# A change to a kernel

A Trainium2 kernel in Tile. Each change is traced through the code before it is run; then its result is given, and at the end why.

## The inputs

From the reference program:

~~~python
D_MODEL = 1024
BATCH = 1
SEQ = 512
DEPTH = 2
N_MIXERS = 3
POOL_WINDOWS = (2, 4, 8, 16)
POOL_GROUPS = len(POOL_WINDOWS)
POOL_GROUP_DIM = D_MODEL // POOL_GROUPS
SGU_CHUNK = 128
SGU_WIDTH = D_MODEL
SGU_HEAD_DIM = 128
SGU_HEADS = SGU_WIDTH // SGU_HEAD_DIM
MLA_HEADS = 16
MLA_Q_LORA = 256
MLA_KV_LORA = 128
MLA_NOPE = 128
MLA_ROPE = 64
MLA_V = 128
ROPE_THETA = 10000.0
Q_BLOCK = 128
D_FF = 4 * D_MODEL
RMS_EPS = 1e-6
LN_EPS = 1e-5
MAX_POS_OFFSET = 4096
N_POOL_LAYERS = len(range(0, DEPTH, N_MIXERS))
N_SGU_LAYERS = len(range(1, DEPTH, N_MIXERS))
N_MLA_LAYERS = len(range(2, DEPTH, N_MIXERS))
DEPTH_2 = 1
HEAD_DIM = 64
D_ATTN = D_MODEL // 2
D_RWKV = D_MODEL - D_ATTN
N_Q_HEADS = D_ATTN // HEAD_DIM
N_KV_HEADS = max(1, N_Q_HEADS // 4)
Q_PER_KV = N_Q_HEADS // N_KV_HEADS
D_KV = N_KV_HEADS * HEAD_DIM
WINDOW = 128
BLOCK = 128
N_BUCKETS = 32
MAX_DISTANCE = 128
N_RWKV_HEADS = D_RWKV // HEAD_DIM
LORA_DECAY = 64
LORA_ICLR = 64
LORA_GATE = 128
def setup_inputs(seed=0):
    out = dict(first_inputs(seed))
    for name, value in second_inputs(seed + 1).items():
        if name != "x":
            out[name + "_2"] = value
    return out
def setup_inputs(seed=0):
    import zlib
    import numpy as np
    out = dict(_drawn_inputs(seed))
    spreads = {}
    factors = {'sgu_ln_g': 2.818,
     'sgu_ln_b': 8.0,
     'norm_mix_post_2': 3.461,
     'norm_ffn_pre_2': 3.413,
     'norm_ffn_post_2': 4.987,
     'sinks_2': 8.0,
     'ln_x_g_2': 4.145,
     'ln_x_b_2': 4.465,
     'conv_b_2': 3.446}
    for name, (base, spread) in spreads.items():
        noise = np.random.default_rng([zlib.crc32(name.encode()), seed]).standard_normal(out[name].shape)
        drawn = base * np.exp(spread * noise) if base else spread * noise
        out[name] = __import__('jax').numpy.asarray(drawn.astype(out[name].dtype))
    for name, factor in factors.items():
        out[name] = (out[name] * factor).astype(out[name].dtype)
    return out
~~~

## The kernel

This version passes the check below. Parts that the changes do not touch are left out, as marked.

~~~python
import math
from contextlib import ExitStack, nullcontext
import concourse.bass as bass
import concourse.tile as tile
from concourse import mybir
F32 = mybir.dt.float32
R32 = mybir.dt.float32r
AF = mybir.ActivationFunctionType
ALU = mybir.AluOpType
AX = mybir.AxisListType
P = 128
T = 512
D = 1024
KD = D // P
HALVES = ((0, T // 2), (T // 2, T))
class Net:
    def __init__(self, tc, ctx, a):
# ... lines 18 to 22 left out
        self.wp = pool("wp", 3)
        self.pool = pool
    def name(self, s):
        self.n += 1
        return f"{s}_{self.n}"
    def psum_pool(self, **tags):
        self.tags = tags
        return self.tc.tile_pool(name=self.name("ps"), bufs=1, space=bass.MemoryType.PSUM)
    def psum(self, tag="mm", bufs=None):
        bufs = self.tags[tag]
        return self.ps.tile([P, T], F32, tag=tag, bufs=bufs, name=self.name("ps"))
    def xs(self, nm):
        return self.xp.tile([P, T], F32, tag="x", bufs=8, name=self.name(nm))
    def split(self, src, hi, lo, eng=None, pin=False):
        self.hi_ins = self.nc.scalar.activation(hi, src, AF.Copy)
        if pin:
            self.tc.keep_in_program_order(self.hi_ins)
        (eng or self.nc.vector).tensor_tensor(out=lo, in0=src, in1=hi.bitcast(F32), op=ALU.subtract)
    def load_w(self, src, a, b, eng=None, pin=False):
        nc = self.nc
        raw = self.wp.tile([P, a, b], F32, tag="raw", bufs=2, name=self.name("raw"))
        nc.sync.dma_start(out=raw, in_=src)
        hi = self.wp.tile([P, a, b], R32, tag="whi", name=self.name("whi"))
# ... lines 46 to 61 stand in the diff
        ins = mm(out, w[0], x[0], start=start, stop=False)
        if pin:
            pin(ins)
        mm(out, w[0], x[1], start=False, stop=False)
        mm(out, w[1], x[0], start=False, stop=stop)
    def by_halves(self, last, then, load=None, n=0, eng=None, at=()):
        units = []
        late = lambda: [load(j, self.nc.gpsimd, j > 1 or eng is not None) for j in range(1, n)]
        r0, r1 = HALVES[0]
        run(last(r0, r1))
        units.append(load(0, eng))
        steps = then(r0, r1)
        free, pin = lambda ins: ins, self.tc.keep_in_program_order
        self.pin_steps = pin if at else free
        if not at:
            run(steps)
            units += late()
        for i, _ in enumerate(last(*HALVES[1], pin if at else None)):
            if i in at:
                next(steps, None)
        if at:
            run(steps)
            units += late()
        self.pin_steps = free
        run(then(*HALVES[1]))
        return units
    def act_pair(self, pool, tag, n=T):
        hi = pool.tile([P, n], R32, tag=tag, name=self.name(tag + "h"))
        lo = pool.tile([P, n], R32, tag=tag, name=self.name(tag + "l"))
        return hi, lo
    def scr(self, n=T, tag="s"):
        return self.sp.tile([P, n], F32, tag=tag, name=self.name(tag))
    def setup(self):
        nc, a, cst = self.nc, self.a, self.cst
        self.ident = cst.tile([P, P], F32, name="ident")
# ... lines 97 to 104 left out
    def load_params(self, rows, key, eng):
        nc = self.nc
        n = sum(ap.shape[0] for _, ap in rows)
        raw = self.sp.tile([P, P], F32, tag="prm", bufs=1, name=f"prm_{key}")
        cols = self.cst.tile([P, n], F32, name=f"pc_{key}")
        at = 0
        where = {}
        for nm, ap in rows:
            eng.dma_start(out=raw[at : at + ap.shape[0], :], in_=ap)
            where[nm] = (at, ap.shape[0])
            at += ap.shape[0]
        ps = self.psum("sm")
        nc.tensor.transpose(ps[:, :n], raw[:n, :], self.ident[:n, :n])
        nc.vector.tensor_copy(cols, ps[:, :n])
        for nm, (o, k) in where.items():
            self.pc[nm] = cols[:, o : o + k]
    def colsum(self, ps, src, r0, r1):
        for b in range(r0 // P, r1 // P):
            self.nc.tensor.matmul(
                ps[:, b : b + 1], src[:, b * P - r0 : (b + 1) * P - r0], self.ones[:, 0:1], start=True, stop=True
# ... lines 125 to 134 left out
        ps = self.psum(tag)
# ... lines 136 to 141 left out
    def sqsum(self, tiles, r0, r1, new=None, eng=None):
        nc = self.nc
        new = new or (lambda: self.scr(r1 - r0))
        acc = new()
        for k, xk in enumerate(tiles):
            dst = acc if k == 0 else new()
# ... lines 148 to 151 left out
    def rms_steps(self, tiles, r0, r1, *how, tag="sm"):
# ... lines 153 to 156 left out
        st = self.psum("ad")
# ... lines 158 to 164 left out
    def ada_load(self, i, col, n, k0, pool, tag, bufs):
        kn = 2048 // n
        raw = pool.tile([P, kn, n], F32, tag=tag, bufs=bufs, name=self.name("ada"))
# ... lines 168 to 170 left out
    def ada_pe(self, ps, part):
        raw, k0, kn, n = part
# ... lines 173 to 175 left out
    def ada_dve(self, acc, part):
        nc = self.nc
        raw, k0, kn, n = part
# ... lines 179 to 186 left out
        ps = self.psum("sm")
        at, todo = 0, []
        for col, n, acc, rows in parts:
# ... lines 190 to 199 left out
    def ada_acc(self, n):
        return self.sp.tile([P, n], F32, tag="adaacc", bufs=3, name=self.name("adaacc"))
    def ada_chunk(self, i, chunk):
        for half in range(2):
# ... lines 204 to 216 left out
    def norm_split1(self, rb, xk, scale, shift, hk, r0=0, r1=T, before=None, last=True):
# ... lines 218 to 224 left out
        hi, lo = hk[0][:, r0:r1], hk[1][:, r0:r1]
# ... lines 226 to 234 left out
    def normer(self, tiles, scale, shift, rms=None):
# ... lines 236 to 246 left out
    def head(self, units, h, after=None):
        pss = [self.psum() for _ in range(2 * len(units))]
        for r0, r1 in HALVES:
# ... lines 250 to 275 left out
    def mlp(self, i, h, g2, extra=iter(()), head=None):
# ... lines 277 to 279 left out
        for g in range(9):
# ... lines 281 to 287 left out
            if pend is not None:
# ... lines 289 to 292 left out
                def put(m, ps, r0, r1):
                    x = self.x[m][:, r0:r1]
                    nc.vector.scalar_tensor_tensor(x, ps[:, 0 : r1 - r0], g2[:, m : m + 1], x, op0=ALU.mult, op1=ALU.add)
# ... lines 296 to 299 left out
    def w2_unit(self, w, g, u, split=True):
# ... lines 301 to 304 left out
    def down(self, pend, put, r0=0, r1=T, pin=None, last=False):
# ... lines 306 to 317 left out
    def first_layer(self):
        nc, a = self.nc, self.a
        with self.tc.tile_pool(name="adp", bufs=1) as adp:
# ... lines 321 to 335 left out
                r = adp.tile([P, T], F32, tag="row", bufs=2, name=self.name("row"))
# ... lines 337 to 343 left out
            rows = [
# ... lines 345 to 351 left out
            xt = [self.wp.tile([P, 2, D], F32, tag=t, bufs=n, name=f"xt{i}") for i, (t, n) in enumerate((("raw", 2), ("raw", 2), ("whi", 3)))]
# ... lines 353 to 362 left out
            xn = [self.wp.tile([P, 2, D], F32, tag="wlo", name=f"xn{i}") for i in range(3)]
# ... lines 364 to 380 left out
            pw = self.wp.tile([P, KD, 256], F32, tag="raw", bufs=2, name="pw")
# ... lines 382 to 397 left out
            pwh = self.wp.tile([P, KD, 256], R32, tag="whi", name="pwh")
            pwl = self.wp.tile([P, KD, 256], R32, tag="wlo", name="pwl")
# ... lines 400 to 427 left out
            w1, pss = [], []
            def part(u):
                if u < 3:
                    w1.append(self.w1_unit(0, u * 256, nc.gpsimd if u < 2 else None))
                cc, ch = 4 * D + u * 256, 3 * D + u * 256
# ... lines 433 to 441 left out
                    r = adp.tile([P, T], F32, tag="row", bufs=2, name=self.name("row"))
# ... lines 443 to 452 left out
            acc, st = self.sqsum(self.x, 0, T), self.psum()
# ... lines 454 to 471 left out
    def load_sgu_spatial(self):
        nc, a = self.nc, self.a
        hi = self.wsp.tile([P, KD, P], R32, name="wshi")
        lo = self.wsp.tile([P, KD, P], R32, name="wslo")
        for q in range(2):
            raw = self.scr().rearrange("p (h s) -> p h s", h=4)
# ... lines 478 to 492 left out
    def sgu_unit(self, q, c, *how):
        src = self.a["sgu_w_in"][0, q * T : (q + 1) * T, c : c + T]
        return self.load_w(src.rearrange("(k p) m -> p k m", p=P), 4, T, *how)
    def sgu(self, h, g1, w):
# ... lines 497 to 499 left out
        st = [self.sp.tile([P, 2, 6], F32, tag="bst", bufs=4, name=f"bst{n}") for n in range(4)]
        mv = self.sp.tile([P, 4, 2], F32, tag="bmv", bufs=1, name="bmv")
        for j in range(2):
# ... lines 503 to 505 left out
            pss = [self.psum() for _ in range(4)]
# ... lines 507 to 518 left out
        nm = self.sp.tile([P, 4], F32, tag="t", bufs=8, name="nm")
# ... lines 520 to 557 left out
        def put(m, ps, r0, r1):
            x = self.x[m][:, r0:r1]
            nc.vector.scalar_tensor_tensor(x, ps[:, 0 : r1 - r0], g1[:, m : m + 1], x, op0=ALU.mult, op1=ALU.add)
        return self.proj_add(a["sgu_w_out"][0], gated, put, SGU_FULL)
    def proj_w(self, w_ap, u):
        return w_ap[:, u * 256 : (u + 1) * 256].rearrange("(k p) m -> p k m", p=P)
    def proj_mm(self, *how, **kw):
        for _ in self.proj_steps(*how, **kw):
            pass
    def proj_steps(self, w, act, pss, r0, r1, k0, k1, pin=None, m0=0):
        for m, ps in enumerate(pss, m0):
# ... lines 569 to 574 left out
    def proj_add(self, w_ap, act, put, full, begun=None):
        load = lambda u: self.load_w(self.proj_w(w_ap, u), KD, 256)
        def unit(u, w, r0, r1, pin=None):
            pss = [self.psum(), self.psum()]
# ... lines 579 to 589 left out
        def rest(r0, r1, pin=None):
            for u, wu in zip(range(full, 4), w):
                if not (begun and wu is begun[0] and r0 == 0):
                    yield from unit(u, wu, r0, r1, pin)
        return rest
    def block2_normer(self):
# ... lines 596 to 602 left out
        def rms(tiles, r0, r1):
# ... lines 604 to 606 left out
            for k, xk in enumerate(tiles):
# ... lines 608 to 615 left out
            st = self.psum("ad")
            for j, ac in enumerate((acc, acf)):
                for b in range(nb):
                    pin(nc.tensor.matmul(
                        st[:, j * nb + b : j * nb + b + 1], ac[:, b * P : (b + 1) * P], self.ones[:, 0:1], start=True, stop=True))
            sm = self.sp.tile([P, 2, nb], F32, tag="m12", bufs=2, name=self.name("m12"))
            nc.vector.tensor_copy(sm.rearrange("p j b -> p (j b)"), st[:, 0 : 2 * nb])
            m2 = self.sp.tile([P, nb], F32, tag="t", bufs=8, name=self.name("m2"))
            nc.vector.scalar_tensor_tensor(m2, sm[:, 0], 1e-6, sm[:, 1], op0=ALU.mult, op1=ALU.add)
            rs2 = self.rstd_from(m2, self.eps12, 1.0 / D, nb)
            m1s.append(sm[:, 0])
# ... lines 627 to 644 left out
        add = None
# ... lines 646 to 650 left out
                pin(add())
            add = lambda x=x, t=t: nc.vector.tensor_tensor(out=x, in0=x, in1=t, op=ALU.add)
        pin(add())
    def as_(self):
        return self.sp.tile([P, T], F32, tag="s", bufs=8, name=self.name("as"))
    def g(self, nm, shape=None):
        return self.mp.tile(shape or [P, T], F32, tag="g", bufs=G_BUFS, name=self.name(nm))
    def ftile(self, src):
        return src
# ... lines 660 to 666 stand in the diff
            self.mc[nm] = t
        self.lw = self.g("lw")
        nc.sync.dma_start(out=self.lw[0:64, :], in_=a["w_decay_up_2"][0])
        nc.sync.dma_start(out=self.lw[64:128, :], in_=a["w_iclr_up_2"][0])
        self.wg = self.mcp.tile([P, T], F32, name="wg")
        nc.sync.dma_start(out=self.wg, in_=a["w_gate_up_2"][0])
        self.oka = self.mcp.tile([P, 4], F32, name="oka")
        nc.vector.tensor_scalar(self.oka, self.pc["k_a"], -1.0, 1.0, op0=ALU.mult, op1=ALU.add)
        self.sinkb = self.mcp.tile([P, 8], F32, name="sinkb")
# ... lines 676 to 684 left out
        ps = self.psum("sm")
# ... lines 686 to 689 left out
        nc.sync.dma_start(out=self.fd, in_=f[0:8, :].unsqueeze(1).to_broadcast([8, P, 384]))
    def proj_tile(self, w, m, h):
        ps = self.psum()
        s = slice(m * P, (m + 1) * P)
# ... lines 694 to 698 left out
    def mixer_tile(self, c, ps):
        nc = self.nc
        t = self.xs(f"p{c}_") if c < 4 else self.g(f"p{c}_")
        if c < 6:
            nc.scalar.copy(t, ps)
# ... lines 704 to 709 left out
    def mixer_first(self, pss):
        nc = self.nc
        self.om = self.mcp.tile([P, 14], F32, name="om")
        nc.vector.tensor_scalar(self.om, self.pc["rwkv_shift_mix"], -1.0, 1.0, op0=ALU.mult, op1=ALU.add)
        self.pt = {}
        for c, ps in zip((18, 19, 10, 11, 6, 7), pss):
# ... lines 716 to 719 left out
    def mixer_proj(self, h, finish):
        nc = self.nc
        pin = self.tc.keep_in_program_order
        def proj(c, w):
            ps = self.psum()
            s = slice(c % 2 * P, (c % 2 + 1) * P)
# ... lines 726 to 731 left out
        nc.gpsimd.memset(self.rst.rearrange("p (c t) -> p c t", t=CH)[:, :, 0:1], 0.0)
# ... lines 733 to 735 left out
        both = lambda gr, f: [f(pr[2 * gr + i]) for i in range(2)]
# ... lines 737 to 782 left out
        t = self.wp.tile([P, 2, 32, 32], F32, tag="whi", bufs=3, name="nt")
# ... lines 784 to 786 left out
        ps = self.psum()
# ... lines 788 to 800 left out
    def small_inverses(self):
# ... lines 802 to 804 left out
        prod = self.wp.tile([P, B * B], F32, tag="wlo", bufs=3, name="prod")
        nc.gpsimd.memset(Tv, 0.0)
        nc.gpsimd.memset(Tv.rearrange("p i c -> p (i c)")[:, 0 : B * B : B + 1], 1.0)
        for j in range(B - 1):
            m, n = B - 1 - j, j + 1
            p3 = prod[:, 0 : m * n].rearrange("p (i c) -> p i c", c=n)
            nc.vector.tensor_tensor(
                out=p3, in0=Tv[:, j, 0:n].unsqueeze(1).to_broadcast([P, m, n]),
                in1=N[:, j, n:B].unsqueeze(2).to_broadcast([P, m, n]), op=ALU.mult)
            nc.vector.tensor_tensor(out=Tv[:, n:B, 0:n], in0=Tv[:, n:B, 0:n], in1=p3, op=ALU.add)
        for h in range(8):
            j, e = h // 2, h % 2
            td = self.td[e]
            dst = bass.AP(td.tensor, td.offset + j * P + e * 64, [[TD_CHUNK // 2, 16], [T, 32], [1, 32]])
            nc.sync.dma_start(out=dst, in_=Tv[16 * h : 16 * h + 16])
    def attn_kv(self):
# ... lines 821 to 823 left out
        for kv in range(2):
            t = self.mcp.tile([P, 2, T], F32, name=f"kz{kv}")
# ... lines 826 to 828 left out
            self.kz.append(t)
        ps = self.psum()
        for n in range(4):
            nc.tensor.transpose(ps[:, n * P : (n + 1) * P], vt[:, n * P : (n + 1) * P], self.ident)
        self.vt = self.g("vt")
        nc.scalar.copy(self.vt, ps)
    def attention(self, hq, n):
        nc = self.nc
        if n == 0:
            self.bias = self.g("bias")
            for e in range(2):
                src = self.fd[2 * hq + e]
                src = bass.AP(src.tensor, src.offset + 127, [[383, P], [1, 256]])
                nc.sync.dma_start(out=self.bias[:, e * 256 : e * 256 + 256], in_=src)
# ... lines 843 to 846 left out
        lo = P if n == 0 else 0
        w = 256 - lo
        b3 = lambda t: t.rearrange("p (e k) -> p e k", e=2)[:, :, lo:256]
        ps = self.psum("at")
# ... lines 851 to 855 left out
        nm = self.sp.tile([P, 2], F32, tag="nm", bufs=3, name=self.name("nm"))
        sm = self.sp.tile([P, 2], F32, tag="sm", bufs=3, name=self.name("sm"))
        nc.vector.tensor_reduce(out=nm, in_=sc[:, :, 0 : w + 1], axis=AX.X, op=ALU.max, negate=True)
        for e in range(2):
            nc.scalar.activation(
                sc[:, e, 0 : w + 1], sc[:, e, 0 : w + 1], AF.Exp, bias=nm[:, e : e + 1], accum_out=sm[:, e : e + 1])
# ... lines 862 to 865 left out
    def attention_out(self, hq, n, sc):
        nc = self.nc
        kv, lo = hq // 2, P if n == 0 else 0
        b3 = lambda t: t.rearrange("p (e k) -> p e k", e=2)[:, :, lo:256]
        tps = self.psum("at")
        for e in range(2):
            for b in range(lo // P, 2):
                nc.tensor.transpose(
                    tps[:, e * 256 + b * P : e * 256 + (b + 1) * P], sc[:, e, b * P - lo : (b + 1) * P - lo], self.ident)
# ... lines 875 to 882 stand in the diff
                    pT[:, e * 256 + b * P : e * 256 + (b + 1) * P], start=b == lo // P, stop=b == 1)
        hi, lo_ = self.mixin[hq]
# ... lines 885 to 1014 stand in the diff
        b3 = lambda t, p=slice(0, P): t[p].unsqueeze(2).to_broadcast([t[p].shape[0], 4, CH])
        m, v = t("om"), t("ov")
        nc.vector.tensor_reduce(out=m, in_=o, axis=AX.X, op=ALU.add)
        nc.vector.scalar_tensor_tensor(o, b3(m), -1.0 / 64, o, op0=ALU.mult, op1=ALU.add)
        sq = self.scr(256).rearrange("p (j m) -> p j m", j=4)
        nc.scalar.activation(sq, o, AF.Square, scale=0.125)
        nc.vector.tensor_reduce(out=v, in_=sq, axis=AX.X, op=ALU.add)
        rs = t("ors")
        nc.gpsimd.tensor_scalar(v, v, 64e-5, None, op0=ALU.add)
        nc.gpsimd.tensor_tensor(out=rs, in0=v, in1=self.mhalf[:, 0:4], op=ALU.pow)
        ob = self.r_q
        for e in range(2):
            p = slice(e * 64, e * 64 + 64)
            nc.vector.tensor_tensor(out=ob[p, :, p], in0=o[p], in1=b3(rs, p), op=ALU.mult)
        ps = self.psum("nm")
        for j in range(4):
            nc.tensor.transpose(ps[:, j * P : (j + 1) * P], ob[:, j, :], self.ident)
        for e in range(2):
            p = slice(e * 64, e * 64 + 64)
            eng = nc.scalar.copy if e else nc.vector.tensor_copy
            eng(self.ot[p, :, c % 2 * CH : (c % 2 + 1) * CH], ps[p].rearrange("p (j m) -> p j m", j=4)[:, :, p])
    def rwkv_out(self, n):
        nc = self.nc
        ns = slice(n * P, (n + 1) * P)
        o = self.ot
        gps = self.psum("at" if n == 3 else "nm")
        for j in range(4):
            cs = slice(j * P, (j + 1) * P)
            nc.tensor.matmul(gps[:, cs], self.wg[:, cs], self.pt[19][:, ns], start=True, stop=True)
# ... lines 1044 to 1047 left out
        for j in range(4):
            hi, lo = self.mixin[4 + j]
            self.split(o[:, j, :], hi[:, ns], lo[:, ns])
    def mixer(self, h, c1, finish, close, w_out):
        nc = self.nc
        self.cd = self.dp.tile([5, 4, P, T], F32, name="cd")
        self.f_mid = self.mcp.tile([P, 4, NCH], F32, name="f_mid")
        self.f_car = self.mcp.tile([P, 4, NCH], F32, name="f_car")
        self.mhalf = self.mcp.tile([P, 16], F32, name="mhalf")
        nc.vector.memset(self.mhalf, -0.5)
        self.bonus = [None] * 4
        self.ad = self.dp.tile([8, 4 * AD_BLOCK], F32, name="ad")
        self.ot = self.mcp.tile([P, 4, P], F32, name="ot")
        self.mixer_consts(c1)
        self.mixer_proj(h, finish)
# ... lines 1063 to 1069 stand in the diff
        def block(n=1):
            for _ in range(n):
                b = next(todo, None)
                if b:
# ... lines 1074 to 1097 stand in the diff
                pin = self.tc.keep_in_program_order
                self.proj_mm(w[0], self.mixin, pss[0], 0, T, 0, 4, pin)
                self.proj_mm(w[1], self.mixin, pss[1][0:1], 0, T // 2, 0, KD, pin)
            self.rwkv_norm(c, o)
            if c == NCH - 1:
                w.append(self.load_w(self.proj_w(w_out, 2), KD, 256, nc.gpsimd, True))
                self.proj_mm(w[1], self.mixin, pss[1][1:], 0, T // 2, 0, KD, pin, m0=1)
            if c % 2:
                self.rwkv_out(c // 2)
            if c + 2 < NCH:
                loc[c + 2] = self.rwkv_local(c + 2)
        return w, pss
    def ffn2(self, h, head, out):
# ... lines 1111 to 1114 left out
        gr = self.hid.tile([P, 2, T], F32, tag="gr", bufs=1, name="gr")
        nc.sync.dma_start(out=gr.rearrange("p j m -> p (j m)"), in_=a["norm_ffn_post_2"][0].partition_broadcast(P))
# ... lines 1117 to 1124 left out
        def residual(n):
            for j in range(2):
                ps = self.psum("sm" if j else "ad")
                for k in range(4):
                    nc.tensor.transpose(ps[:, k * P : (k + 1) * P], self.x[j * 4 + k][:, n * P : (n + 1) * P], self.ident)
                nc.scalar.copy(xt[n][:, j, :], ps)
        def down(n, j, w2, hid):
            ps = self.psum()
            ns = slice(n * P, (n + 1) * P)
            for kk, (hi, lo) in enumerate(hid):
                w = w2[kk // 2]
                s = slice(j * T, (j + 1) * T)
                self.mm3(ps, (hi[:, ns], lo[:, ns]), (w[0][:, kk % 2, s], w[1][:, kk % 2, s]), kk == 0, kk == len(hid) - 1)
            return ps
        pend = None
        for g in range(9):
            if g < 8:
                hid = []
                for u in range(2):
# ... lines 1144 to 1146 left out
                    for m in range(2):
                        t = conv(product(m, wg), c + m)
                        nc.scalar.activation(t, t, AF.Gelu_apprx_tanh)
                        gate.append(t)
                    wv = None if head else self.ffn_unit(2 * u + 4 * g + 1)
                    for m in range(2):
# ... lines 1153 to 1155 left out
                        self.split(t, *hh)
                        hid.append(hh)
            if pend is not None:
                w2 = [self.w2_unit(a["w_ffn_down_2"][0], g - 1, u, False) for u in range(2)]
                for n in range(4):
                    if g == 2:
                        residual(n)
                    for j in range(2):
                        ps, to = down(n, j, w2, pend), f[n][:, j, :]
                        if g == 1:
                            nc.scalar.copy(to, ps)
# ... lines 1167 to 1187 left out
class Prep:
    def __init__(self, n, j):
        self.n, self.j = n, j
        self.cs = slice(j * P, (j + 1) * P)
# ... lines 1192 to 1195 left out
        for rows, bias in ((slice(0, 64), "w0"), (slice(64, 128), "a0")):
# ... lines 1197 to 1202 left out
    def decay(self):
        n, nc, j, sg = self.n, self.n.nc, self.j, self.sg
        v3 = lambda t: t.rearrange("p (c t) -> p c t", t=CH)
        L = n.scr()
        nc.vector.tensor_tensor_scan(L, n.rst, sg, 0.0, op0=ALU.mult, op1=ALU.add)
        lm = n.sp.tile([P, NCH], F32, tag="lm", bufs=2, name=n.name("lm"))
        nc.vector.tensor_copy(lm, v3(L)[:, :, MID])
        mid = n.f_mid[:, j, :]
        nc.scalar.activation(mid, lm, AF.Exp, scale=-DECAY)
        nc.vector.tensor_tensor(
            out=v3(L), in0=v3(L), in1=lm.unsqueeze(2).to_broadcast([P, NCH, CH]), op=ALU.subtract)
        nc.vector.tensor_tensor(out=sg, in0=L, in1=sg, op=ALU.subtract)
        eb = n.scr()
        nc.scalar.activation(sg, sg, AF.Exp, scale=-DECAY)
        nc.scalar.activation(eb, L, AF.Exp, scale=DECAY)
        nc.scalar.activation(L, L, AF.Exp, scale=-DECAY)
        self.er, self.eb, self.ea = L, eb, sg
        nc.vector.tensor_tensor(
            out=n.f_car[:, j, 0 : NCH - 1], in0=v3(L)[:, 0 : NCH - 1, CH - 1], in1=mid[:, 1:NCH], op=ALU.mult)
    def keys(self):
        n, nc, pc, j = self.n, self.n.nc, self.n.pc, self.j
        ps = n.psum()
        kk = n.g("kk")
        nc.vector.tensor_copy(
            kk.rearrange("p (n e m) -> p n e m", n=4, e=2), n.kn[:, j % 2].unsqueeze(3).to_broadcast([P, 4, 2, 64]))
        for b in range(4):
            ns = slice(b * P, (b + 1) * P)
            n.tc.keep_in_program_order(nc.tensor.transpose(ps[:, ns], kk[:, ns], n.ident))
        nc.vector.scalar_tensor_tensor(kk, n.pt[10 + j], pc["k_k"][:, j : j + 1], ps, op0=ALU.mult, op1=ALU.mult)
        at = self.ea
        nc.vector.scalar_tensor_tensor(at, kk, -1.0, at, op0=ALU.mult, op1=ALU.mult)
        nc.sync.dma_start(out=n.cd[0, j], in_=at)
        nc.vector.tensor_tensor(out=kk, in0=kk, in1=self.av, op=ALU.mult)
        nc.vector.tensor_tensor(out=kk, in0=kk, in1=self.eb, op=ALU.mult)
        nc.sync.dma_start(out=n.cd[2, j], in_=kk)
        self.at, self.bt = at, kk
    def scores(self):
        n, nc, j = self.n, self.n.nc, self.j
        for e in range(2):
            p = slice(e * 64, e * 64 + 64)
            ps = n.psum()
            for b in range(4):
                ns = slice(b * P, (b + 1) * P)
                n.tc.keep_in_program_order(nc.tensor.matmul(ps[:, ns], self.bt[p, ns], self.at[p, ns], start=True, stop=True))
            sc = n.ada_acc(T)
            nc.scalar.copy(sc, ps)
            h = 2 * j + e
            ad = n.ad[h]
            nc.sync.dma_start(
                out=bass.AP(ad.tensor, ad.offset, [[P, P], [AD_BLOCK, 4], [1, P]]),
                in_=sc.rearrange("p (n t) -> p n t", n=4))
            nc.sync.dma_start(
                out=n.nt[16 * h : 16 * h + 16], in_=bass.AP(ad.tensor, ad.offset, [[AD_BLOCK // 4, 16], [P, 32], [1, 32]]))
    def rest(self):
# ... lines 1257 to 1259 left out
        nc.sync.dma_start(out=n.cd[1, j], in_=self.er)
# ... lines 1261 to 1263 left out
        nc.sync.dma_start(out=n.cd[3, j], in_=eb)
        nc.vector.scalar_tensor_tensor(av, av, pc["r_k"][:, j : j + 1], r, op0=ALU.mult, op1=ALU.mult)
    def bonus(self):
        n, nc = self.n, self.n.nc
        ps = n.psum()
        n.tc.keep_in_program_order(nc.tensor.matmul(ps, n.mc["bd64"], self.av, start=True, stop=True))
        b = n.g("bonus")
        nc.scalar.copy(b, ps)
        n.bonus[self.j] = b
CN = {}
DVE_CHUNKS = (0, 5)
# ... lines 1275 to 1286 stand in the diff
TD_CHUNK = CH * T + 64
DECAY = math.exp(-0.5)
def run(steps):
    while True:
        try:
            next(steps)
        except StopIteration as e:
            return e.value
def make_consts():
    import numpy as np
    parts, at = [], 0
    def put(name, arr):
        nonlocal at
        full = np.zeros((P, arr.shape[1]), np.float32)
        full[: arr.shape[0]] = arr
        CN[name] = (at, at + arr.shape[1])
        at += arr.shape[1]
        parts.append(full)
    put("ident", np.eye(P))
    s_, t_ = np.arange(P)[:, None], np.arange(P)[None, :]
    band, band0 = [], []
    for win in (2, 4, 8, 16):
        near = (s_ <= t_) & (t_ < s_ + win)
        band.append((near / float(win) - (s_ == t_))[:, 16:])
        band0.append(near / np.minimum(t_ + 1.0, win) - (s_ == t_))
    put("band", np.concatenate(band, axis=1))
# ... lines 1313 to 1322 stand in the diff
    put("hsel", hs.reshape(P, 32))
    put("bd64", half)
    rel = 255 - np.arange(384)
    inside = (rel >= 0) & (rel < 128)
    nn = np.maximum(rel, 0)
    large = 16 + (np.log(np.maximum(nn, 1) / 16.0) / math.log(8.0) * 16).astype(np.int64)
    bucket = np.where(nn < 16, nn, np.minimum(large, 31))
    put("onehot", (np.arange(32)[:, None] == bucket[None, :]) & inside[None, :])
    put("winmask", np.tile(np.where(inside, 0.0, -1e30)[None, :], (8, 1)))
    return np.concatenate(parts, axis=1).astype(np.float32)
CONSTS = make_consts()
def build(tc, out, stop=99, **a):
    with ExitStack() as ctx:
# ... lines 1336 to 1338 left out
        n.hp = n.pool("hp", 16)
        n.pc = {}
        cps = ctx.enter_context(ExitStack())
        n.ps = cps.enter_context(n.psum_pool(mm=6, sm=1, ad=1))
# ... lines 1343 to 1348 left out
        with ExitStack() as c1:
            n.hid = c1.enter_context(tc.tile_pool(name="hid", bufs=24))
            with tc.tile_pool(name="wsp", bufs=1) as n.wsp:
                def extra():
                    rows = [
# ... lines 1354 to 1356 left out
                    rows += [(nm, a[nm + "_2"].rearrange("i (r p) -> (i r) p", p=P)) for nm in (
                        "norm_mix_pre", "norm_mix_post", "norm_ffn_pre", "norm_ffn_post", "rwkv_shift_mix",
                        "w0", "a0", "k_k", "k_a", "ln_x_g")]
                    rows.append(("r_k", a["r_k_2"].rearrange("i (r h) n -> (i r) (h n)", h=2)))
                    n.load_params(rows, "b", nc.gpsimd)
                    yield
                    for ch in (1, 0, 2):
                        yield from n.ada_chunk(1, ch)
                    n.load_sgu_spatial()
                    yield
                    dp0 = n.pool("dp0", space=bass.MemoryType.DRAM)
                    n.td_all = dp0.tile([2, NCH * TD_CHUNK], F32, name="td")
                    zt = n.scr()
                    nc.gpsimd.memset(zt, 0.0)
                    m = 2 * NCH * TD_CHUNK // P // 9
                    nc.sync.dma_start(
                        out=bass.AP(n.td_all.tensor, n.td_all.offset, [[9 * m, P], [m, 9], [1, m]]),
                        in_=zt[:, 0:m].unsqueeze(1).to_broadcast([P, 9, m]))
                    yield
                    for ch in (4, 3, 5):
                        yield from n.ada_chunk(1, ch)
# ... lines 1378 to 1389 left out
        with ExitStack() as c1:
            n.mcp = c1.enter_context(tc.tile_pool(name="mcp", bufs=1))
            n.mp = c1.enter_context(tc.tile_pool(name="mp", bufs=G_BUFS))
            n.dp = c1.enter_context(tc.tile_pool(name="dp", bufs=1, space=bass.MemoryType.DRAM))
            pss = n.head(units, h)
# ... lines 1395 to 1397 left out
            w_out = a["w_out_2"][0]
            with ExitStack() as c2:
                w, pss = n.mixer(h, c2, finish, cps.close, w_out)
                mix = [n.g("mix") for _ in range(4)] + [n.kz[j // 2][:, j % 2, :] for j in range(4)]
                put = lambda m, ps, r0, r1: nc.scalar.copy(mix[m][:, r0:r1], ps[:, 0 : r1 - r0])
# ... lines 1403 to 1411 left out
            rows = a["conv_w_2"][0].rearrange("j (r p) -> (j r) p", p=P)
# ... lines 1413 to 1423 left out
        with ExitStack() as c1:
            n.hid = c1.enter_context(tc.tile_pool(name="hid2", bufs=16))
# ... lines 1426 to 1453 left out
~~~

## The check

Each version is built for the chip and then run in the instruction-level simulator with its race detector on. The run must end, and the outputs must be finite and agree with the reference within bounds. A version can fail by a data race, a semaphore race, a deadlock, NaN or inf, wrong values, a read of memory that it has not written, or a refusal by the build. The simulator fills memory that was never written with NaN and refuses most reads of bytes that still belong to an earlier tile. Tile gives a tile its slot at its first write; tiles of one tag take their slots in the order in which the code first writes them, while other ready work may be reordered; a deadlock over slots is found when the kernel is built.

## Change 1, to the kernel above

~~~diff
--- before.py
+++ after.py
@@ -46,16 +46,14 @@
         lo = self.wp.tile([P, a, b], R32, tag="wlo", name=self.name("wlo"))
         self.split(raw, hi, lo, eng, pin)
         return hi, lo
-    def load_w4(self, src, tile, eng):
+    def load_w4(self, src):
+        raw = self.wp.tile([P, KD, 256], F32, tag="raw", bufs=2, name=self.name("raw"))
+        self.nc.sync.dma_start(out=raw, in_=src)
         hi = self.wp.tile([P, KD, 256], R32, tag="whi", name=self.name("whi"))
         lo = self.wp.tile([P, KD, 256], R32, tag="wlo", name=self.name("wlo"))
-        raws = []
-        for j in range(4):
-            raw = tile("raw").rearrange("p (k m) -> p k m", k=2)
-            self.nc.sync.dma_start(out=raw, in_=src[:, 2 * j : 2 * j + 2, :])
-            raws.append(raw)
-        for j in range(4):
-            self.split(raws[j], hi[:, 2 * j : 2 * j + 2, :], lo[:, 2 * j : 2 * j + 2, :], eng)
+        for j in range(0, KD, 2):
+            k = slice(j, j + 2)
+            self.split(raw[:, k, :], hi[:, k, :], lo[:, k, :])
         return hi, lo
     def mm3(self, out, w, x, start, stop, pin=None):
         mm = self.nc.tensor.matmul
@@ -660,7 +658,7 @@
     def mixer_consts(self, c1):
         nc, a = self.nc, self.a
         self.mc = {}
-        for nm in ("mask4", "lvl", "hsel", "bd64"):
+        for nm in ("mask2", "lvl", "hsel", "bd64"):
             c0, c1_ = CN[nm]
             t = self.mcp.tile([P, c1_ - c0], F32, name="c_" + nm)
             nc.sync.dma_start(out=t, in_=a["consts"][:, c0:c1_])
@@ -875,8 +873,8 @@
         pT = self.sp.tile([P, T], F32, tag="s", bufs=8, name=self.name("pT"))
         nc.scalar.copy(b3(pT), b3(tps))
         ops = self.psum("at")
-        for e in range(2):
-            for b in range(lo // P, 2):
+        for b in range(lo // P, 2):
+            for e in range(2):
                 m = n - 1 + b
                 nc.tensor.matmul(
                     ops[e * 64 : e * 64 + 64, 0:P], self.vt[:, m * P + kv * 64 : m * P + kv * 64 + 64],
@@ -885,130 +883,114 @@
         self.split(ops[:, 0:P], hi[:, n * P : (n + 1) * P], lo_[:, n * P : (n + 1) * P])
     def rings(self):
         nc = self.nc
-        w = lambda tag, nm, n: [
-            self.wp.tile([P, 2048], F32, tag=tag, bufs=n, name=f"{nm}{i}") for i in range(n)]
-        hi, lo, raw = w("whi", "rhi", 3), w("wlo", "rlo", 3), w("raw", "rraw", 2)
-        q = lambda t, i: t[:, i * 1024 : (i + 1) * 1024].rearrange("p (j k m) -> p j k m", j=4, k=2)
-        self.r_bb = [q(hi[1], 0), q(hi[1], 1)]
-        self.r_ba = [q(hi[i // 2 * 2], i % 2) for i in range(4)]
-        self.r_tm = [raw[i // 2][:, (i % 2) * 1024 : (i % 2 + 1) * 1024].rearrange("p (k j m) -> p k j m", k=2, j=4) for i in range(4)]
-        self.r_a = [lo[i].rearrange("p (j k m) -> p j k m", j=4, k=4) for i in (1, 2, 0)]
-        self.r_bv = [self.g(f"bv{i}", [P, 4, P]) for i in range(2)]
-        self.r_tv = [self.g(f"tv{i}", [P, 4, P]) for i in range(3)]
-        for t in (hi[1], hi[0], hi[2]):
-            nc.gpsimd.memset(t, 0.0)
-        h = [self.hp.tile([P, T], F32, tag="h", name=f"rh{i}") for i in range(13)]
-        j4 = lambda t: t.rearrange("p (j m) -> p j m", j=4)
-        k2 = lambda t: t.rearrange("p (k j m) -> p k j m", k=2, j=2)
-        self.r_t, self.r_x, self.r_u = [j4(t) for t in h[0:2]], j4(h[2]), [j4(t) for t in h[3:6]]
-        self.r_r = [k2(h[6]), k2(h[7])]
-        self.r_z = [[k2(h[8]), k2(h[9])], [k2(h[10]), k2(h[11])]]
-        self.r_q = j4(h[12])
+        hi, lo = [self.wp.tile([P, 4, T], F32, tag=t, bufs=3, name="r" + t) for t in ("whi", "wlo")]
+        h = [self.hp.tile([P, 4, P], F32, tag="h", name=f"rh{i}") for i in range(13)]
+        g = [self.g("rg", [P, 4, P]) for _ in range(4)]
+        flat = lambda t: t.rearrange("p j m -> p (j m)")
+        two = lambda t: [flat(t)[:, i * 256 : i * 256 + 256].rearrange("p (j m) -> p j m", j=4) for i in range(2)]
+        pair = lambda t, i: t[:, i * 2 : i * 2 + 2, :].rearrange("p i m -> p (i m)").rearrange("p (j k m) -> p j k m", j=4, k=2)
+        self.r_s, self.r_tv = h[0:2], h[2:4]
+        self.r_l = [pair(hi, 0), pair(hi, 1), pair(lo, 0)]
+        self.r_ab = [t.rearrange("p j (k m) -> p j k m", k=2) for t in h[4:7]]
+        self.r_bk, self.r_zv = h[7:10], h[10:13]
+        self.r_uv = [lo[:, 2].rearrange("p (j m) -> p j m", j=4), lo[:, 3].rearrange("p (j m) -> p j m", j=4), g[0]]
+        self.r_u = two(g[1]) + two(g[2])[0:1]
+        self.r_x = two(g[2])[1]
+        self.r_q = g[3]
+        nc.gpsimd.memset(self.r_q, 0.0)
+        nc.gpsimd.memset(self.r_zv[0], 0.0)
+        self.r_r = [self.mcp.tile([P, 2, CH], F32, name=f"r1{i}") for i in range(2)]
         part = [self.hp.tile([P, T], R32, tag="h", name=f"rp{i}") for i in range(3)]
         part += [self.mp.tile([P, T], R32, tag="g", bufs=G_BUFS, name=f"rp{i}") for i in range(3, 8)]
         self.mixin[4:8] = [(part[2 * j], part[2 * j + 1]) for j in range(4)]
-        for t in [*self.r_bv, self.r_q]:
-            nc.gpsimd.memset(t, 0.0)
     def rwkv_local(self, c):
         nc = self.nc
-        ba, bb, bv = self.r_ba[c % 4], self.r_bb[c % 2], self.r_bv[c % 2]
+        S, TV, L, AB = self.r_s[c % 2], self.r_tv[c % 2], self.r_l[c % 3], self.r_ab[c % 3]
+        BK, ZV, UV = self.r_bk[c % 3], self.r_zv[c % 3], self.r_uv[c % 3]
         cs = slice(c * CH, (c + 1) * CH)
         for e in range(2):
-            p = slice(e * 64, e * 64 + 64)
-            es = slice(e * 64, e * 64 + 64)
-            for kind, dst in ((2, bb[p, :, 0, es]), (0, ba[p, :, 0, es]), (3, bb[p, :, 1, es]), (1, ba[p, :, 1, es]), (4, bv[p, :, es])):
+            p, q = HALF[e], HALF[1 - e]
+            for kind, dst in ((2, S[p, :, p]), (3, S[p, :, q]), (0, L[p, :, 0, p]), (1, L[p, :, 1, p]), (4, TV[p, :, q])):
                 nc.sync.dma_start(out=dst, in_=self.cd[kind, :, p, cs].rearrange("j p t -> p j t"))
-        A = self.r_a[c % 3]
-        ar = self.ada_acc(T).rearrange("p (j m t) -> p j m t", j=4, m=2)
-        for m in range(2):
-            nc.sync.dma_start(out=ar[:, :, m, :], in_=self.cd[m, :, :, cs].rearrange("j p t -> p j t"))
-        for j in range(4):
-            if j % 2 == 0:
-                ps = self.psum("lo")
-            for i in range(2):
-                at = (j % 2 * 2 + i) * P
-                nc.tensor.matmul(ps[:, at : at + P], bb[:, j, i, :], ar[:, j, :, :], start=True, stop=True)
-            half = ps[:, j % 2 * 256 : j % 2 * 256 + 256].rearrange("p (k t) -> p k t", k=4)
-            e2 = lambda t: t.rearrange("p k (e t) -> p k e t", e=2)
-            nc.vector.tensor_tensor(
-                out=e2(A[:, j]), in0=half.unsqueeze(2).to_broadcast([P, 4, 2, CH]),
-                in1=e2(self.mc["mask4"].rearrange("p (k m) -> p k m", k=4)), op=ALU.mult)
-        p3 = lambda t: t.rearrange("p (j m) -> p j m", j=4)
-        T32, X, U32 = self.r_t[c % 2], self.r_x, self.r_u[c % 3]
-        for e in range(2):
             td = self.td[e]
             nc.sync.dma_start(
-                out=T32[e * 64 : e * 64 + 64], in_=bass.AP(td.tensor, td.offset + c * TD_CHUNK, [[T, 64], [1, T]]))
+                out=TV[p, :, p], in_=bass.AP(td.tensor, td.offset + c * TD_CHUNK + e * CH, [[T, CH], [P, 4], [1, CH]]))
+        m2 = self.mc["mask2"].rearrange("p (m t) -> p m t", m=2)
+        pss = [self.psum("lo").rearrange("p (j m t) -> p j m t", j=4, m=2) for e in range(2)]
+        for j in range(4):
+            for e in range(2):
+                p = HALF[e]
+                nc.tensor.matmul(pss[e][:, j], S[p, j, :], L[p, j, :, p], start=True, stop=True)
+        for e in range(2):
+            p, q = HALF[e], HALF[1 - e]
+            b = lambda r: m2[r].unsqueeze(1).to_broadcast([CH, 4, 2, CH])
+            nc.vector.tensor_tensor(out=AB[p], in0=pss[e][p], in1=b(p), op=ALU.mult)
+            nc.vector.tensor_tensor(out=L[q, :, :, p], in0=pss[e][q], in1=b(q), op=ALU.mult)
+        X, U = self.r_x, self.r_u[c % 3]
+        p4 = lambda t: t.rearrange("p (j m) -> p j m", j=4)
         ps = self.psum("lo")
         for j in range(4):
-            nc.tensor.transpose(ps[:, j * P : (j + 1) * P], T32[:, j, :], self.ident)
-        nc.scalar.copy(U32, p3(ps))
+            nc.tensor.transpose(ps[:, j * P : (j + 1) * P], TV[:, j, :], self.ident)
+        for e in range(2):
+            p, q = HALF[e], HALF[1 - e]
+            nc.scalar.copy(U[p], p4(ps)[p, :, p])
+            nc.vector.tensor_copy(ZV[q, :, p], p4(ps)[q, :, p])
+            nc.scalar.copy(UV[q, :, p], p4(ps)[q, :, p])
+        c4 = lambda t: t[:, 0:256].rearrange("p (j m) -> p j m", j=4)
+        ps = c4(self.psum("lo"))
+        for j in range(4):
+            for p in HALF:
+                nc.tensor.matmul(ps[p, j], AB[p, j, 0], TV[p, j, p], start=True, stop=True)
+        nc.vector.tensor_tensor(out=X, in0=ps, in1=self.mc["lvl"].unsqueeze(1).to_broadcast([P, 4, CH]), op=ALU.mult)
+        ps = c4(self.psum("lo"))
+        for j in range(4):
+            for p in HALF:
+                nc.tensor.matmul(ps[p, j], X[p, j], U[p, j], start=True, stop=True)
+        nc.vector.tensor_tensor(out=U, in0=U, in1=ps, op=ALU.add)
         ps = self.psum("lo")
         for j in range(4):
-            nc.tensor.matmul(ps[:, j * P : (j + 1) * P], A[:, j, 0, :], T32[:, j, :], start=True, stop=True)
-        nc.vector.tensor_tensor(out=X, in0=p3(ps), in1=self.mc["lvl"].unsqueeze(1).to_broadcast([P, 4, P]), op=ALU.mult)
-        ps = self.psum("lo")
-        for j in range(4):
-            nc.tensor.matmul(ps[:, j * P : (j + 1) * P], X[:, j, :], U32[:, j, :], start=True, stop=True)
-        U = U32
-        nc.vector.tensor_tensor(out=U, in0=U32, in1=p3(ps), op=ALU.add)
-        tm = [self.r_tm[c % 4][:, 0], self.r_tm[c % 4][:, 1], self.r_tv[c % 3]]
-        for i in range(3):
-            ps = self.psum("lo")
-            for j in range(4):
-                nc.tensor.transpose(ps[:, j * P : (j + 1) * P], bv[:, j, :] if i == 2 else bb[:, j, i, :], self.ident)
-            nc.scalar.copy(tm[i], p3(ps))
-        return ba, tm, A, U
-    def rwkv_chain(self, c, loc, Z, gr, o):
-        nc = self.nc
-        ba, tm, A, U = loc
-        js = (2 * gr, 2 * gr + 1)
-        p3 = lambda t: t.rearrange("p (j m) -> p j m", j=2)
-        at = lambda ps, j: ps[:, (j % 2) * P : (j % 2 + 1) * P]
-        ps = self.psum("ch")
-        for j in js:
-            if Z is not None:
-                nc.tensor.matmul(at(ps, j), ba[:, j, 0, :], Z[:, j % 2, :], start=True, stop=False)
-            nc.tensor.matmul(at(ps, j), A[:, j, 2, :], tm[2][:, j, :], start=Z is None, stop=True)
-        r1ub = self.r_r[gr]
-        r1, ub = r1ub[:, 0], r1ub[:, 1]
-        nc.scalar.copy(r1, p3(ps[:, 0:256]))
+            nc.tensor.transpose(ps[:, j * P : (j + 1) * P], S[:, j, :], self.ident)
+        nc.scalar.copy(BK, p4(ps))
+        return L, AB, U, BK, ZV, UV
+    def rwkv_chain(self, c, loc, gr, o):
+        nc = self.nc
+        L, AB, U, BK, ZV, UV = loc
+        js = slice(2 * gr, 2 * gr + 2)
+        je = [(i, 2 * gr + i, e) for i in range(2) for e in range(2)]
+        new = lambda: self.psum("ch")[:, 0:P].rearrange("p (j m) -> p j m", j=2)
+        r1 = self.r_r[gr]
+        ps = new()
+        for i, j, e in je:
+            p = HALF[e]
+            nc.tensor.matmul(ps[p, i], L[:, j, 0, p], ZV[:, j, p], start=True, stop=True)
+        nc.scalar.copy(r1, ps)
         yield
-        ps = self.psum("ch")
-        for j in js:
-            nc.tensor.matmul(at(ps, j), U[:, j, :], r1[:, j % 2, :], start=True, stop=True)
-        nc.scalar.copy(ub, p3(ps[:, 0:256]))
+        ps = new()
+        for i, j, e in je:
+            p = HALF[e]
+            nc.tensor.matmul(ps[p, i], U[p, j], r1[p, i], start=True, stop=True)
+        for p in HALF:
+            nc.scalar.copy(UV[p, js, p], ps[p])
         yield
-        Zn = None
         if c < NCH - 1:
-            ps = self.psum("ch")
-            for j in js:
-                nc.tensor.matmul(at(ps, j), tm[0][:, j, :], ub[:, j % 2, :], start=True, stop=False)
-                nc.tensor.matmul(at(ps, j), tm[1][:, j, :], tm[2][:, j, :], start=False, stop=True)
-            Zt = self.r_z[gr][c % 2]
-            Zn, zf = Zt[:, 0], Zt[:, 1]
-            fc = lambda j: self.f_car[:, j, c : c + 1]
-            if Z is None:
-                for j in js:
-                    nc.vector.tensor_scalar(Zn[:, j % 2, :], at(ps, j), fc(j), None, op0=ALU.mult)
-            else:
-                for j in js:
-                    nc.gpsimd.tensor_scalar(zf[:, j % 2, :], Z[:, j % 2, :], fc(j), None, op0=ALU.mult)
-                for j in js:
-                    nc.vector.scalar_tensor_tensor(
-                        Zn[:, j % 2, :], at(ps, j), fc(j), zf[:, j % 2, :], op0=ALU.mult, op1=ALU.add)
+            ps = new()
+            for i, j, e in je:
+                p = HALF[e]
+                nc.tensor.matmul(ps[p, i], BK[:, j, p], UV[:, j, p], start=True, stop=True)
+            zn = self.r_zv[(c + 1) % 3]
+            for p in HALF:
+                to, f = zn[p, js, p], self.f_car[p, js, c].unsqueeze(2).to_broadcast([CH, 2, CH])
+                if c:
+                    nc.vector.tensor_tensor(out=to, in0=ps[p], in1=ZV[p, js, p], op=ALU.add)
+                nc.vector.tensor_tensor(out=to, in0=to if c else ps[p], in1=f, op=ALU.mult)
         yield
-        ps = self.psum("ch")
-        for j in js:
-            if Z is not None:
-                nc.tensor.matmul(at(ps, j), ba[:, j, 1, :], Z[:, j % 2, :], start=True, stop=False)
-            nc.tensor.matmul(at(ps, j), A[:, j, 1, :], ub[:, j % 2, :], start=Z is None, stop=False)
-            nc.tensor.matmul(at(ps, j), A[:, j, 3, :], tm[2][:, j, :], start=False, stop=True)
-        for e in range(2):
-            p = slice(e * 64, e * 64 + 64)
-            eng = nc.scalar.copy if e else nc.vector.tensor_copy
-            eng(o[p, js[0] : js[0] + 2, :], p3(ps[:, 0:256])[p, :, e * 64 : e * 64 + 64])
-        return Zn
+        ps = new()
+        for j in (0, 1):
+            for p in HALF:
+                nc.tensor.matmul(ps[p, j], L[:, 2 * gr + j, 1, p], ZV[:, 2 * gr + j, p], start=True, stop=False)
+            for p in HALF:
+                nc.tensor.matmul(ps[p, j], AB[p, 2 * gr + j, 1], UV[p, 2 * gr + j, p], start=False, stop=True)
+        nc.vector.tensor_copy(o[:, js, :], ps)
     def rwkv_norm(self, c, o):
         nc = self.nc
         t = lambda nm: self.sp.tile([P, 4], F32, tag="t", bufs=8, name=self.name(nm))
@@ -1063,7 +1045,6 @@
         close()
         self.mixin = [None] * 8
         self.ps = c1.enter_context(self.psum_pool(at=3, lo=2, ch=2, nm=1))
-        Z = [None, None]
         self.rings()
         blocks = [(hq, n) for hq in range(4) for n in range(4)]
         ahead, todo = [], iter(blocks)
@@ -1074,24 +1055,21 @@
                     ahead.append(self.attention(*b))
                 if len(ahead) > 1 or not b and ahead:
                     ahead.pop(0)()
-        def raw4():
-            raw = self.wp.tile([P, 4, T], F32, tag="raw", bufs=2, name="wraw")
-            it = iter(range(4))
-            return lambda nm: raw[:, next(it), :]
         block(AHEAD)
         loc = {0: self.rwkv_local(0), 1: self.rwkv_local(1)}
         for c in range(NCH):
             o = self.ada_acc(256).rearrange("p (j m) -> p j m", j=4)
-            steps = [self.rwkv_chain(c, loc[c], Z[gr], gr, o) for gr in range(2)]
+            steps = [self.rwkv_chain(c, loc[c], gr, o) for gr in range(2)]
             for _ in range(3):
                 for st in steps:
                     next(st)
                 if _ == 0:
                     block(PER[c * 2])
-            Z = [run(st) for st in steps]
+            for st in steps:
+                run(st)
             block(PER[c * 2 + 1])
             if c == NCH - 2:
-                w = [self.load_w4(self.proj_w(w_out, u), f, getattr(nc, W4) if W4 else None) for u, f in enumerate((raw4(), self.xs))]
+                w = [self.load_w4(self.proj_w(w_out, u)) for u in range(2)]
             if c == NCH - 1:
                 block(len(blocks))
                 pss = [[self.psum(t) for _ in range(2)] for t in ("lo", "at")]
@@ -1275,12 +1253,12 @@
 DVE_U = 3
 AHEAD = 4
 AT = ((0, 8, 14), (), (0, 8, 14), (0, 8, 14, 44))
-W4 = None
 PER = [1] * 16
 SGU_FULL, OUT_FULL = 2, 2
 XB = (0, 112, 224, 336, 384)
 G_BUFS = 26
 CH = 64
+HALF = (slice(0, CH), slice(CH, 2 * CH))
 NCH = T // CH
 MID = CH // 2 - 1
 AD_BLOCK = P * P + P
@@ -1313,10 +1291,9 @@
     put("band0", np.concatenate(band0, axis=1))
     i = np.arange(P)
     half = (i[:, None] // CH) == (i[None, :] // CH)
-    s_, t_ = i[:, None] % CH, i[None, :] % CH
-    strict, incl = half & (s_ < t_), half & (s_ <= t_)
-    put("mask4", np.concatenate([strict, incl, strict, incl], axis=1))
-    put("lvl", half & (s_ >= CH // 2) & (t_ < CH // 2))
+    s_, t_ = i[:, None] % CH, i[None, :CH]
+    put("mask2", np.concatenate([s_ < t_, s_ <= t_], axis=1))
+    put("lvl", (s_ >= CH // 2) & (t_ < CH // 2))
     hs = np.zeros((P, 4, 8))
     for j in range(4):
         hs[i, j, 2 * j + i // CH] = 1
~~~

### Trace

1. Hunks in order.
- `load_w4`: one `raw` tile [P,8,256] of tag "raw" (bufs 2), one DMA, four splits into "whi"/"wlo".
- `mixer_consts`: `mask4` becomes `mask2`.
- `attention_out`: loops swapped, b outer and e inner, into one "at" bank.
- `rings`: new tiles from tags whi, wlo, h (13), g (4), and two mcp tiles; memsets only on `r_q` and `r_zv[0]`.
- `rwkv_local`: new DMAs into S, L, TV; 64-row matmuls into "lo" banks.
- `rwkv_chain`: 64×64 and 128×64 matmuls into "ch" banks.
- `mixer`: `Z` and `raw4` removed.
- Constants: `HALF`, `mask2` [P,128], `lvl` [P,64].

2. `load_w4`. 8·256·4 = 8 KiB, equal to the [P,4,T] raw size. It runs twice at c = 6 and takes both raw slots, which `rings` no longer holds. `rings` holds one whi and one wlo slot of three, so both `load_w4` pairs find a free slot. The third load at c = 7 is written after the last chain has read L. No slot cycle arises here.

3. `attention_out`. For n ≥ 1 the order is (b0,e0,start), (b0,e1,start), (b1,e0), (b1,e1). Does the second start clear the first group's bits? The Trainium skill, "PSUM — Partial Sum Buffer", gives the zero region as bank × written quadrants. e0 writes partitions 0–63 and e1 writes 64–127, so the regions are disjoint and both groups accumulate. Both operands span all 128 rows, so only the column tiles differ, and those may share a bank.

4. Who writes each ring before it is read.
- S: kinds 2 and 3 fill `S[p,:,p]` and `S[p,:,q]` for e = 0, 1, so all four blocks are written.
- TV: `TV[p,:,q]` comes from kind 4 and `TV[p,:,p]` from `td`. The td offsets run to c·TD_CHUNK + 64 + 63·512 + 384 + 63 = c·TD_CHUNK + 32767, under TD_CHUNK = 32832.
- L: `L[p,:,m,p]` comes from DMA and `L[q,:,:,p]` from the masked `pss[e][q]`. `L[:, j, 0, p]` is therefore fully written.
- `r_l[2]` uses rows 0–1 of `lo` and `r_uv` uses rows 2–3, with no overlap.
- ZV at c = 0: `ZV[p,:,p]` is the memset of `r_zv[0]`, and `ZV[q,:,p]` comes from the transpose. For c = 1 and c = 7, `zn = self.r_zv[(c + 1) % 3]` wrote the diagonal in the chain before.
- UV: `UV[p, js, p]` is written in stage 2 and `UV[q,:,p]` in local, both before stage 3.
- AB, U, X and BK are written in both halves.

Dropping the memsets leaves no unwritten read.

5. Ring reuse. `rwkv_local(c+2)` is traced after chain c and before chain c+1. Its index (c+2)%3 differs from (c+1)%3, so L, AB, U, BK, ZV and UV of c+1 survive. S and TV are read only inside their own local call, so depth 2 suffices.

6. First matmuls in `rwkv_local`. `pss[0]` takes row tile 0 (`S[0:64]`) and `pss[1]` takes row tile 64. They are two live tiles and so two banks, matching `lo=2`. The VectorE reads pair `pss[e][q]` with `b(q)` on the same partitions, with one PSUM input each. This place is sound.

7. `nc.tensor.matmul(ps[p, j], AB[p, j, 0], TV[p, j, p], start=True, stop=True)` inside `for p in HALF`, with one tile `ps = c4(self.psum("lo"))`.
- j = 0: rows 0–63 write partitions 0–63, columns 0–63; then rows 64–127 write partitions 64–127, columns 0–63.
- j = 3 repeats this at columns 192–255.

Two row tiles write one bank back to back. The Trainium skill, "PSUM — Partial Sum Buffer", quotes that different row tiles cannot access one bank at the same time and that software must synchronise them. Tile gives two TensorE instructions queue order only, and no other engine's instruction lies between them. The measured collision is per bank × quadrant, and these writes fall on quadrants 0–1 and 2–3. This is a fault by the quoted bank rule, but not by the measured one. The X·U loop and `U[p, j] · r1[p, i]` have the same shape.

8. Last stage of `rwkv_chain`, one "ch" tile, c = 0, gr = 0.
- j = 0: A0 (K = 128, out 0–63, start), A1 (K = 128, out 64–127, start), B0 (`AB[0:64]`, rows 0–63, out 0–63), B1 (rows 64–127, out 64–127).
- j = 1: the same at columns 64–127.

The bits hold, since j = 1's start comes after j = 0's group has ended and leaves the data in place. On row tiles, B0 and B1 again differ in row tile within one bank, in different quadrants. On quadrants 0–1 the neighbours are A0→B0 and B0→A0 of the next j, on quadrants 2–3 A1→B1 and B1→A1 of the next j. Each such pair includes a 128-row matmul, and of this stage's 64-row matmuls only row tile 0 writes quadrants 0–1 and only row tile 64 writes quadrants 2–3, so no pair of disjoint row tiles meets on a quadrant. The hazard is that of step 7.

9. Values of that stage. `pss[e][p]` = bᵀ[a, r], masked strict and inclusive, gives AB. `pss[e][q]` = kᵀ[a, r] goes into L's q rows. Stage 1 contracts [a; A_ka] with [Z; V], which is the old r1. Stage 3 contracts `BK[:, j, p]`: after transposing S, rows p hold bᵀ and rows q hold kᵀ, against [ub; V], as before. V check: `TV[q,:,p]` holds kind 4 of head q in columns p, so its transpose lies at rows p, columns q. The copy `ZV[q, :, p] ← p4(ps)[q, :, p]` takes the transpose of `TV[p,:,q]`, which is head p with time on rows q. That is the correct head. `(ps + Z)·f` equals the old `ps·f + Z·f`. `lvl` and `mask2` are the old diagonal blocks cut to 64 columns. No value error shows.

10. Copies from one bank by ScalarE and VectorE (`U`, `ZV`, `UV`) are on one tile, and Tile serialises same-bank pairs of two engines. The two-SBUF-input multiply takes `to` and `f_car[p]`, which start on the same partition.

11. Tag counts. h stays at 13 + 3 = 16 against `hp` 16. Tag g drops from 5 + 5 to 4 + 5. mcp gains 1 KiB and loses more from the masks. `stop=True` in `prep.scores` uses a separate tile per e, so the passing code kept row tiles in separate banks and offers no precedent for step 7.

12. Weighing. Writes before reads, slots, written bits and values all close. The open item is step 7. On every schedule, 64-row matmuls from row tiles 0 and 64 are issued into one bank with queue order only, first in `rwkv_local(0)`. The disjoint quadrants leave real room for a pass, because the measured collision needs a shared quadrant. The stated rule is per bank, so a PSUM bank conflict is the likelier first failure.

Verdict before the run: it fails with a data race (chance of passing: 46 in 100).

### Result

The version passed the check.

## Why change 1 passed

A near version failed with a data race:

~~~text
PsumBankConflict: PSUM bank conflict (core 0): PE WRITE(ps_1389_8839) and the earlier PE WRITE(ps_1389_8839) both use PSUM bank 5, partitions 0-31, and nothing orders them: the earlier instruction is PE instruction #5329 and engine PE is only synchronized with PE instructions through #5317. PSUM collision: two Tensor Engine matmuls from different row tiles (stationary operands at SBUF partitions 64 and 0, tiling mode 64x64) write the same PSUM bank quadrant (partitions 0-63 and 0-63) without ordering. The PE array runs different row tiles of one tiling mode concurrently; on trn2 this is NRT error 1004 (PSUM_COLLISION) at 4 or more fp32 columns per matmul and silently wrong sums at 1-2 column [cut]
~~~

From that version to this one:

~~~diff
--- before.py
+++ after.py
@@ -899,4 +899,5 @@
         self.r_q = g[3]
         nc.gpsimd.memset(self.r_q, 0.0)
+        nc.gpsimd.memset(self.r_zv[0], 0.0)
         self.r_r = [self.mcp.tile([P, 2, CH], F32, name=f"r1{i}") for i in range(2)]
         part = [self.hp.tile([P, T], R32, tag="h", name=f"rp{i}") for i in range(3)]
@@ -959,9 +960,8 @@
         new = lambda: self.psum("ch")[:, 0:P].rearrange("p (j m) -> p j m", j=2)
         r1 = self.r_r[gr]
-        rows = lambda e: slice(0, P) if c else HALF[1 - e]
         ps = new()
         for i, j, e in je:
-            p, r = HALF[e], rows(e)
-            nc.tensor.matmul(ps[p, i], L[r, j, 0, p], ZV[r, j, p], start=True, stop=True)
+            p = HALF[e]
+            nc.tensor.matmul(ps[p, i], L[:, j, 0, p], ZV[:, j, p], start=True, stop=True)
         nc.scalar.copy(r1, ps)
         yield
@@ -987,7 +987,6 @@
         ps = new()
         for j in (0, 1):
-            for e in range(2):
-                p, r, jj = HALF[e], rows(e), 2 * gr + j
-                nc.tensor.matmul(ps[p, j], L[r, jj, 1, p], ZV[r, jj, p], start=True, stop=False)
+            for p in HALF:
+                nc.tensor.matmul(ps[p, j], L[:, 2 * gr + j, 1, p], ZV[:, 2 * gr + j, p], start=True, stop=False)
             for p in HALF:
                 nc.tensor.matmul(ps[p, j], AB[p, 2 * gr + j, 1], UV[p, 2 * gr + j, p], start=False, stop=True)
~~~

The tightest place is the last stage of `rwkv_chain`, where two matmuls accumulate into the same `ps[p, j]`. The rule comes from the message. Two matmuls from different row tiles of one tiling mode may not write one bank quadrant unordered.

In the near version, `rows = lambda e: slice(0, P) if c else HALF[1 - e]` made the first matmul 64 rows at c = 0. For e = 0, `L[r, jj, 1, p]` starts at partition 64 and writes partitions 0-63. `AB[p, 2 * gr + j, 1]` starts at partition 0 and writes the same partitions. In the printed code these two lines are the only ones that fit the message within one tile: partitions 64 and 0, mode 64x64, outputs 0-63 and 0-63.

This version reads `L[:, 2 * gr + j, 1, p]` over all 128 rows, so that matmul is no longer 64x64. `nc.gpsimd.memset(self.r_zv[0], 0.0)` supplies the zero state that the extra rows read at c = 0. In `rwkv_local` and `rwkv_chain`, every remaining 64-row matmul in a bank that both row tiles share takes rows `p` and writes `ps[p, ...]`, so each quadrant sees one row tile.

The Trainium skill, "PSUM — Partial Sum Buffer", measures the collision per bank × quadrant, as the message does. It also quotes a stricter vendor rule per bank. That page reports no chip run of two row tiles on different quadrants of one bank.

The trace in hindsight. Step 12 went wrong: "The stated rule is per bank, so a PSUM bank conflict is the likelier first failure." It assumed that the check enforces the quoted vendor sentence.

Step 7 had already found "a fault by the quoted bank rule, but not by the measured one". The same page states its own rule as guarding by bank × quadrant, with the whole bank as the simple version, and reports the row-tile error for one bank × quadrant. In `ps[p, j], AB[p, j, 0], TV[p, j, p]` the single index `p` ties row tile 0 to partitions 0-63 and row tile 64 to partitions 64-127. This pattern stands in the passing version and was not reported.

Step 8 closed the real risk with "no pair of disjoint row tiles meets on a quadrant", then carried step 7's doubt forward. The recounts hold: 32767 under 32832, 13 + 3 = 16, and 1 KiB in mcp.

To carry over. Where a change packs 64-row matmuls into one PSUM tile, list for each output quadrant the start partition and tiling mode of every matmul that writes it. The measured collision, and the one the check reported, is two row tiles of one mode on the same bank × quadrant.
